# A change to a kernel

A Trainium2 kernel in raw Bass. Each change is traced through the code before it is run; then its result is given, and at the end why.

## The inputs

From the reference program:

~~~python
D_MODEL = 1024
BATCH = 1
SEQ = 512
DEPTH = 2
GRID_W = 64
CTX_LEN = 256
HEAD_DIM = 64
ROPE_BASE = 10000.0
EPS = 1e-6
NEG = -1e30
A_Q_HEADS = D_MODEL // (2 * HEAD_DIM)
A_KV_HEADS = 2
WINDOW = 128
BLOCK = 128
B_DV = 128
B_DK = 64
B_HEADS = D_MODEL // (2 * B_DV)
GATE_RANK = 16
GATE_TAU = 16.0
GLA_CHUNK = 64
C_HEADS = D_MODEL // HEAD_DIM
NA_ROWS = 8
NA_COLS = 16
NA_QCOLS = 16
NA_KCOLS = 32
D_FF = -(-8 * D_MODEL // (3 * 256)) * 256
A_Q = A_Q_HEADS * HEAD_DIM
A_KV = A_KV_HEADS * HEAD_DIM
B_QK = B_HEADS * B_DK
B_V = B_HEADS * B_DV
AB_SIZES = (A_Q, A_KV, A_KV, B_QK, B_QK, B_V, B_V, GATE_RANK, GATE_RANK)
AB_SPLITS = [int(s) for s in np.cumsum(AB_SIZES)[:-1]]
AB_IN = int(sum(AB_SIZES))
AB_OUT = A_Q + B_V
N_EVEN = (DEPTH + 1) // 2
N_ODD = DEPTH // 2
kernel_name = "hybrid_window_gla_natten_dit_block"
_drawn_inputs = setup_inputs
def setup_inputs(seed: int = 0) -> dict:
    key = jax.random.key(seed)
    ks = jax.random.split(key, 24)
    f32 = jnp.float32
    nrm = lambda k, shape, fan_in: jax.random.normal(k, shape, f32) * fan_in ** -0.5
    gain = lambda k, shape: 1.0 + 0.02 * jax.random.normal(k, shape, f32)
    return {
        "x": jax.random.normal(ks[0], (BATCH, SEQ, D_MODEL), f32),
        "c": jax.random.normal(ks[1], (BATCH, D_MODEL), f32),
        "ctx": jax.random.normal(ks[2], (BATCH, CTX_LEN, D_MODEL), f32),
        "c_ctx": jax.random.normal(ks[3], (D_MODEL,), f32),
        "w_mod": 0.5 * nrm(ks[4], (DEPTH, D_MODEL, 6 * D_MODEL), D_MODEL),
        "b_mod": 0.02 * jax.random.normal(ks[5], (DEPTH, 6 * D_MODEL), f32),
        "g_mix_pre": gain(ks[6], (DEPTH, D_MODEL)),
        "g_mix_post": gain(ks[7], (DEPTH, D_MODEL)),
        "g_ffn_pre": gain(ks[8], (DEPTH, D_MODEL)),
        "g_ffn_post": gain(ks[9], (DEPTH, D_MODEL)),
        "w_ffn_in": nrm(ks[10], (DEPTH, D_MODEL, 2 * D_FF), D_MODEL),
        "w_ffn_out": nrm(ks[11], (DEPTH, D_FF, D_MODEL), D_FF),
        "ab_w_in": nrm(ks[12], (N_EVEN, D_MODEL, AB_IN), D_MODEL),
        "ab_w_out": nrm(ks[13], (N_EVEN, AB_OUT, D_MODEL), AB_OUT),
        "a_sink": jax.random.normal(ks[14], (N_EVEN, A_Q_HEADS), f32),
        "gla_gate_f_w": nrm(ks[15], (N_EVEN, GATE_RANK, B_QK), GATE_RANK),
        "gla_gate_f_b": 0.1 * jax.random.normal(ks[16], (N_EVEN, B_QK), f32),
        "gla_gate_b_w": nrm(ks[17], (N_EVEN, GATE_RANK, B_QK), GATE_RANK),
        "gla_gate_b_b": 0.1 * jax.random.normal(ks[18], (N_EVEN, B_QK), f32),
        "gla_norm_g": gain(ks[19], (N_EVEN, B_V)),
        "na_w_in": nrm(ks[20], (N_ODD, D_MODEL, 3 * D_MODEL), D_MODEL),
        "na_w_out": nrm(ks[21], (N_ODD, D_MODEL, D_MODEL), D_MODEL),
        "na_rel_bias": 0.1 * jax.random.normal(ks[22], (N_ODD, C_HEADS, 2 * NA_ROWS - 1, 2 * NA_COLS - 1), f32),
    }
def setup_inputs(seed=0):
    import zlib
    import numpy as np
    out = dict(_drawn_inputs(seed))
    spreads = {}
    factors = {'g_mix_pre': 4.401,
     'g_mix_post': 7.03,
     'g_ffn_pre': 5.18,
     'g_ffn_post': 7.042,
     'a_sink': 64.0,
     'gla_gate_f_b': 5.285,
     'gla_gate_b_b': 6.475,
     'gla_norm_g': 8.0,
     'na_rel_bias': 8.0}
    for name, (base, spread) in spreads.items():
        noise = np.random.default_rng([zlib.crc32(name.encode()), seed]).standard_normal(out[name].shape)
        drawn = base * np.exp(spread * noise) if base else spread * noise
        out[name] = __import__('jax').numpy.asarray(drawn.astype(out[name].dtype))
    for name, factor in factors.items():
        out[name] = (out[name] * factor).astype(out[name].dtype)
    return out
~~~

## The kernel

This version passes the check below. Parts that the changes do not touch are left out, as marked.

~~~python
from contextlib import ExitStack
import numpy as np
import concourse.bass as bass
from concourse import mybir
F32, F32R, BF16 = mybir.dt.float32, mybir.dt.float32r, mybir.dt.bfloat16
ALU, ACT = mybir.AluOpType, mybir.ActivationFunctionType
AX = mybir.AxisListType.X
P = 128
D = 1024
KT = D // P
SEQ, CTX = 512, 256
LT, CT = SEQ // P, CTX // P
NT = LT + CT
TOK = SEQ + CTX
# ... lines 15 to 17 left out
AQ, AKV, BQK, BV, RANK = 512, 128, 256, 512, 16
C_AQ, C_AK, C_AV = 0, AQ, AQ + AKV
C_BQ = C_AV + AKV
C_BK = C_BQ + BQK
C_BV = C_BK + BQK
C_BO = C_BV + BV
AB_IN = C_BO + BV + 2 * RANK
CH = 64
GRID = 64
EPS = 1e-6
NEG = -1e30
SCALE = 0.125
RAW, RING = 3, 3
KEPT = RING
BIAS_ROW = 31
BIAS_HEAD = 15 * BIAS_ROW
BIAS_PAD = 16
# ... lines 35 to 41 stand in the diff
    nf = 16
    inv = (10000.0 ** (-np.arange(nf, dtype=np.float32) / nf)).astype(np.float32)
    t = np.arange(SEQ)
    ang = [(t // GRID).astype(np.float32)[None] * inv[:, None], (t % GRID).astype(np.float32)[None] * inv[:, None]]
    cos, sin = np.zeros((P, SEQ), np.float32), np.zeros((P, SEQ), np.float32)
    for p in range(P):
        a = ang[(p % 64) // 32][p % 16]
        cos[p] = np.cos(a)
# ... lines 50 to 56 left out
    for tile in range(LT):
        qc = 16 * tile + col(np.arange(P))
        cs = np.clip(qc - 8, 0, GRID - 16)[:, None]
        kc = np.concatenate([8 * first + col(np.arange(CH * n)) for first, n in near_runs(tile)])[None]
# ... lines 61 to 65 left out
def weight_units(a):
    units, start = [], {}
    def begin(name):
        start[name] = len(units)
    def fm(w, parts):
        src = w.rearrange("(k p) n -> p k n", p=P)
        units.append([("fm", at, width, src[:, :, c:c + width]) for at, c, width in parts])
    def tm(w, k, parts):
        units.append([("tm", at, width, w[k * P:(k + 1) * P, c:c + width]) for at, c, width in parts])
    def ffn_in(name, l, js):
        begin(name)
        for j in js:
            fm(a["w_ffn_in"][l], [(0, j * P, P)])
            fm(a["w_ffn_in"][l], [(0, DFF + j * P, P)])
    def rows(name, w, ks):
        begin(name)
        for k in ks:
            tm(w, k, [(0, 0, D)])
# ... lines 84 to 93 stand in the diff
    parts += [[(0, C_AQ + 64 * j, 64), (64, C_AQ + 64 * (j + 4), 64)] for j in range(4)]
    for part in parts:
        fm(w, part)
    w = a["ab_w_out"][0]
    for name, n in (("out0L", KT), ("out0C", KT - KEPT)):
        begin(name)
        for k in range(n):
            if k < 4:
                units.append([("top", 0, D, w[64 * k:64 * k + 64]), ("bottom", 0, D, w[64 * k + 256:64 * k + 320])])
            else:
                tm(w, k, [(0, 0, D)])
    for half in range(2):
        ffn_in(("fi0L", half), 0, range(FH * half, FH * half + FH))
        rows(("fo0L", half), a["w_ffn_out"][0], range(FH * half, FH * half + FH))
    ffn_in("fi0C", 0, range(FT))
    rows("fo0C", a["w_ffn_out"][0], range(FT))
# ... lines 110 to 114 left out
    for k in range(KT):
        tm(w, k, [(0, 2 * D, D)])
    begin("v1C")
    for k in range(KT - KEPT):
        tm(w, k, [(0, 2 * D, D)])
    rows("out1L", a["na_w_out"][0], range(KT))
    for half in range(2):
        ffn_in(("fi1L", half), 1, range(FH * half, FH * half + FH))
        rows(("fo1L", half), a["w_ffn_out"][1], range(FH * half, FH * half + FH))
    return units, start
# ... lines 125 to 127 left out
def projection_steps():
    rows = {(0, 0): 3, (0, 1): 3, (1, 0): 2, (1, 1): 2, (2, 0): 2, (2, 1): 2, (3, 0): 2}
    steps, m = {}, 3 * KT
    for at, n in rows.items():
        steps.setdefault(at, []).append(("rows", list(range(m, m + n))))
        m += n
    for at, names in {
            (0, 0): (("z", 2), ("z", 3), ("columns", 2)), (0, 1): (("z", 4), ("z", 5)),
            (1, 1): (("cum", 0), ("cum", 1), ("columns", 3)), (2, 0): (("cum", 2), ("cum", 3), ("cum", 4)),
            (2, 1): (("cum", 5), ("kt", 0), ("kt", 1)), (3, 0): (("kt", 2), ("kt", 3), ("kt", 4)),
            (3, 1): (("kt", 5), ("columns", 4)), (4, 0): (("ds", 0), ("ds", 1)), (4, 1): (("ds", 2), ("ds", 3)),
            (5, 0): (("ds", 4), ("ds", 5)), (5, 1): (("ds", 6), ("ds", 7)), (6, 0): (("ds", 8), ("ds", 9)),
# ... lines 140 to 148 left out
def late_rows():
# ... lines 150 to 154 left out
    steps["v0"] = list(range(2 * KT, 3 * KT))
# ... lines 156 to 168 left out
def key_runs(layer, t, x):
    if layer == 1:
        near, at = [], 2 * P * x
        for first, n in near_runs(t):
            near.append((at, CH * first, CH * n))
            at += CH * n
        return near + [(2 * P, SEQ, CTX)] if x == 0 else [(0, SEQ, CTX)] + near
    runs = []
    for at, u in enumerate(window_keys(t)):
# ... lines 178 to 181 left out
        else:
            runs.append((at * P, u * P, P))
    return runs
def build(nc, a, out):
    units, start = weight_units(a)
    late_steps, late_loads = late_rows()
    n_units = len(units)
    landed_value, count = [], [0] * RAW
    for u, parts in enumerate(units):
        count[u % RAW] += 16 * len(parts)
        landed_value.append(count[u % RAW])
    def unit_width(u):
        return sum(width for layout, _, width, _ in units[u] if layout != "bottom") * {"fm": KT, "four": 4}.get(units[u][0][0], 1)
    def sp(name):
        return start[name]
# ... lines 197 to 200 left out
    by_dve[sp("v0")] = True
    low_no = [sum(x == by_dve[u] for x in by_dve[:u]) for u in range(n_units)]
    with ExitStack() as ctx:
        def sb(name, shape, dt=F32, scope=ctx):
            return scope.enter_context(nc.sbuf_tensor(name, shape, dt))
# ... lines 206 to 216 left out
            sb("before", [P, D], scope=early)
            rel = sb("rel", [P, 2, 8, BIAS_RUN], scope=early)
            on1 = sb("on1", [P, 2 * P], scope=early)
        with ExitStack() as early:
            sb("before_r", [P, 5 * D], scope=early)
            r_tok = sb("r_tok", [P, NT, 2 * RANK], scope=early)
        gate_rows = nc.dram_tensor("gate_rows", (4, 2, D), F32).ap()
# ... lines 224 to 253 left out
        with ExitStack() as s1:
# ... lines 255 to 260 left out
            b_v = sb("b_v", [P, NT, BV], scope=s1)
# ... lines 262 to 264 left out
            r_t = sb("r_t", [33, TOK], scope=s1)
            gw = sb("gw", [33, 2 * BQK], scope=s1)
            a_k = sb("a_k", [P, TOK], scope=s1)
            a_v = sb("a_v", [P, NT, AKV], scope=s1)
# ... lines 269 to 299 left out
        PS = ctx.enter_context(nc.psum_tensor("ps", [P, 8, 512], F32))
        def ps(bank, lo, hi, p0=0, p1=P):
            return PS[p0:p1].rearrange("p b n -> p (b n)")[:, bank * 512 + lo:bank * 512 + hi]
# ... lines 303 to 308 left out
        gl_min, gl_av, r_out, r_turned, r_in, rope_in = map(sem, ("gl_min", "gl_av", "r_out", "r_turned", "r_in", "rope_in"))
# ... lines 310 to 321 left out
        (v_act, v_dve, fe_act, fe_dve, rope_m, rope_done, bo_done, fe1_act) = map(sem, (
            "v_act", "v_dve", "fe_act", "fe_dve", "rope_m", "rope_done", "bo_done", "fe1_act"))
# ... lines 324 to 336 left out
        TM = [("v0", 6), ("out0L", 4), ("out0C", 2), (("fo0L", 0), 4), (("fo0L", 1), 4), ("fo0C", 2), ("v1L", 4),
# ... lines 338 to 353 left out
            if i == tiles - 1:
                eng.wait_ge(w_used, sp(name) + k_units)
            else:
                eng.wait_ge(tm_done, base + i + 1)
        def slot_free(eng, u):
            for n, name in enumerate(("out0C", "v1C")):
                if sp(name) <= u < sp(name) + KEPT:
                    eng.wait_ge(w_again, n * KEPT + u - sp(name) + 1)
# ... lines 362 to 367 stand in the diff
            return (w_lo_dve if by_dve[s] else w_lo_done), low_no[s] + 1
        def gate_load(eng, j):
            eng.wait_ge(gate_out, 16 * (j + 1))
            if j == 1:
                eng.wait_ge(mod_summed, 6)
            if gb_after[j]:
                eng.wait_ge(post_n, gb_after[j])
            else:
                eng.wait_ge(gl_o, NT)
            rows, n = gate_rows[j], 2 if j < 2 else 1
            eng.dma_start(gate_b[:, 0:n], bass.AP(rows.tensor, rows.offset, [[0, P], [D, n], [1, D]]))\
# ... lines 379 to 428 left out
        def in0_rows(i, half):
            return [m for name, x in in0_steps.get((i, half), ()) if name == "rows" for m in x]
# ... lines 431 to 462 left out
        def turned(name, t, k, n):
            dst, src = full_of(name, t)[:, k, :], ps(pre_bank(name, n), k * P, (k + 1) * P)
            if name == "mix1" and t < LT:
                return (dst.rearrange("p (b r c) -> p r b c", b=8, c=8), src.rearrange("p (r b c) -> p r b c", b=8, c=8))
            return dst, src
        def rel_load(g, part=0):
            b, r = divmod(part, 8)
            p = 64 * b + 8 * r
            first = BIAS_PAD + (8 * g + 7) * BIAS_HEAD + (7 - r) * BIAS_ROW - 1 - 8 * b
            first = 2 * BIAS_PAD + 16 * BIAS_HEAD - 1 - (first + BIAS_RUN - 1)
            return rel[p:p + 8, g], bass.AP(a["rel_rev"].tensor, first, [[1, 8], [BIAS_HEAD, 8], [1, BIAS_RUN]])
# ... lines 474 to 515 left out
        def _(sync):
# ... lines 517 to 519 left out
            for name in ("g_mix_pre", "g_mix_post", "g_ffn_pre", "g_ffn_post", "gla_norm_g"):
                src = a[name].rearrange("l (r n) -> (l r) n", n=P)
                n = src.shape[0]
                sync.dma_start(par_rows[at:at + n, 1, :], src).then_inc(par_in, 16)
                at += n
            for src in (a["c"].rearrange("b (r n) -> (b r) n", n=P), a["c_ctx"].rearrange("(r n) -> r n", n=P)):
                sync.dma_start(par_rows[at:at + KT, 1, :], src).then_inc(par_in, 16)
# ... lines 527 to 530 left out
            for u, parts in enumerate(units):
                if u in (sp("v0") + 1, sp("v0") + 2):
                    first = KT + 4 * (u - sp("v0") - 1)
                    for m in range(first, first + 4):
                        mod_load(sync, m)
                if u == sp("v0") + RAW:
                    for dst, src in ((mask_in[:, 0:LT * 2 * P], a["k_near"]), (mask_in[:, LT * 2 * P:], a["k_window"]),
                                     (tri[:].rearrange("p a n -> p (a n)"), a["k_tri"])):
                        sync.dma_start(dst, src).then_inc(consts_in, 16)
                if u == sp("v0") + RAW + 2:
# ... lines 541 to 550 left out
                if u == sp("in0") + 11:
                    sync.wait_ge(gl_q, NT)
                    sync.wait_ge(gl_k, NT)
                    for dst, src in ((cos, a["k_cos"]), (sin, a["k_sin"])):
                        sync.dma_start(dst, src).then_inc(rope_in, 16)
# ... lines 556 to 560 left out
                for layout, at, width, src in parts:
# ... lines 562 to 569 left out
                    sync.dma_start(dst, src).then_inc(landed[u % RAW], 16)
# ... lines 571 to 575 left out
        def _(pool):
# ... lines 577 to 582 left out
            def feed(s):
                while fed[0] <= s:
                    if not by_dve[fed[0]]:
                        low_part(pool, fed[0])
                    fed[0] += 1
# ... lines 588 to 640 left out
            for p, (t, g, f) in enumerate(PAIRS[1]):
# ... lines 642 to 657 left out
                if p < 4:
                    if p == 0:
                        pool.wait_ge(pre_xs, PRE["mix1"] + NT)
                    pool.wait_ge(v_act, NT + LT)
                    u, rows = (2, 0, 3, 1)[p], slice(0, 64) if p % 2 == 0 else slice(64, P)
                    pool.wait_ge(at_b, 2 * (p + 1))
                    pool.tensor_copy(v_mix[rows, p // 2, :], c_v[rows, u, :]).then_inc(v_mixed, 1)
# ... lines 665 to 680 left out
        def _(act):
            fed = [0]
            junk_written = []
            def square(src, ssq, done, value, into=junk):
                if junk_written:
                    act.wait_ge(*junk_written.pop())
                act.activation(into[:, 0:src.shape[1]], src, ACT.Square, accum_out=ssq).then_inc(done, 1)
                junk_written.append((done, value))
            def feed(s):
                while fed[0] <= min(s, n_units - 1):
                    u = fed[0]
                    width = unit_width(u)
                    act.wait_ge(landed[u % RAW], landed_value[u])
                    slot_free(act, u)
                    act.activation(w_hi[:, u % RING, 0:width], w_raw[:, u % RAW, 0:width],
                                   ACT.Copy).then_inc(w_hi_done, 1)
                    fed[0] += 1
            def mod_copy(b):
# ... lines 699 to 704 left out
                act.activation(row_place(b), ps(mod_bank(b), 0, 256), ACT.Copy).then_inc(mod_copied, 1)
# ... lines 706 to 721 left out
            def pre_round(name, i, tiles):
# ... lines 723 to 725 left out
                act.activation(tile_of(h_hi, name, t), full_tile(name, t), ACT.Copy).then_inc(pre_hi, 1)
            def post_square(name, i, k_units=None):
                n = POST[name] + i
                if k_units is None:
                    act.wait_ge(post_y, n_y[name] + i + 1)
                    src = y_half[:, i, :]
                else:
                    wait_tm(act, tm_name[name], i, k_units)
                    src = ps(tm_bank(name, i), 0, D)
                square(src, ssq_post[:, n:n + 1], post_ssq, n + 1)
            def gate_store(j):
# ... lines 737 to 740 left out
                act.activation(tri[0:2 * KT, 0, :], ps(GATE_BANK[j], 0, P, 0, 2 * KT), ACT.Copy).then_inc(gate_copied, 1)
# ... lines 742 to 744 left out
            def ffn_in(name, n_js, width, hooks=None, in_front=None):
                s, f0 = sp(name), FI[name]
                for j in range(n_js):
# ... lines 748 to 758 left out
                    act.activation(hid_hi[:, j * width:(j + 1) * width], hid_f[:, f % 2, 0:width], ACT.Copy)\
# ... lines 760 to 765 left out
            def attention(layer, meanwhile):
                pairs, q0, c0 = PAIRS[layer], PAIR0[layer], CHUNK0[layer]
                prob = (prob0, prob1)[layer]
                def evacuate(p):
# ... lines 770 to 773 left out
                    act.activation(turned_probs(layer, p)[:, 0, 0:m], ps(4, 0, m), ACT.Copy).then_inc(at_ea, 1)
                    if s_cols(layer, p) > m:
                        act.wait_ge(at_t5, fifths(layer, p))
                        act.activation(turned_probs(layer, p)[:, :, m:m + P],
                                       ps(4, 0, 2 * P).rearrange("p (x n) -> p x n", x=2), ACT.Copy).then_inc(at_e5, 1)
# ... lines 779 to 786 left out
                def inverse_rows(c):
# ... lines 788 to 790 left out
                    act.activation(mixed_out(layer), ps(6 + (c0 + c) % 2, 2 * P, 4 * P), ACT.Copy).then_inc(at_rc, 1)
                def high(c):
                    t, g, f = pairs[2 * c]
                    src = mixed_out(layer).rearrange("p (f n) -> p f n", f=2)
                    act.wait_ge(at_on, c0 + c + 1)
                    if layer == 0:
                        act.activation(h_hi[:, f:f + 2, t * P:(t + 1) * P], src, ACT.Copy).then_inc(at_hi, 1)
                        return
                    for i in range(2):
                        dst, order = group_out(layer, t, g, f + i)
                        last = act.activation(dst(h_hi), order(src[:, i]), ACT.Copy)
# ... lines 802 to 821 left out
            act.dma_start(gw[0:RANK, 0:BQK], a["gla_gate_f_w"][0]).then_inc(gw_in, 16)
            act.dma_start(gw[RANK:2 * RANK, BQK:], a["gla_gate_b_w"][0]).then_inc(gw_in, 16)
            act.dma_start(gw[2 * RANK:, 0:BQK], a["gla_gate_f_b"]).then_inc(gw_in, 16)
            act.dma_start(gw[2 * RANK:, BQK:], a["gla_gate_b_b"]).then_inc(gw_in, 16)
# ... lines 826 to 829 left out
            def take_turned(i):
                act.wait_ge(pre_tr, i + 1)
                act.activation(x_t[:, 0:4, i * P:(i + 1) * P],
                               ps(pre_bank("mix0", i), 0, 4 * P).rearrange("p (k n) -> p k n", k=4),
                               ACT.Copy).then_inc(pre_half, 1)
# ... lines 835 to 840 left out
            feed(sp("v0"))
# ... lines 842 to 845 left out
            for k in range(KT):
                if k == KT // 2:
                    mod_copy(1)
                if k in (0, KT // 2):
                    act.wait_ge(mod_done, 1 if k == 0 else 2)
                    act.wait_ge(*(mod_half, 1) if k == 0 else (mod_der, 1))
                for lc, cols in enumerate((slice(0, SEQ), slice(SEQ, TOK))):
                    last = act.activation(h_hi[:, k, cols], x_t[:, k, cols], ACT.Identity,
                                          bias=mod_col[:, 0, lc, k:k + 1], scale=pre_a[:, 0, lc, k:k + 1])
# ... lines 855 to 864 stand in the diff
                lat, con = ps(2 * (i % 2), 0, SEQ), ps(2 * (i % 2) + 1, 0, CTX)
                if i >= 8:
                    dst = a_k if i == 8 else a_q[:, i - 9]
                    act.activation(dst[:, SEQ:], con, ACT.Copy).then_inc(fe_act, 1)
                    return
                if i < 2:
                    dst, fn, scale = b_k[:, i], ACT.Copy, 1.0
                    if i == 0:
                        act.wait_ge(masks_done, 1)
                elif i < 4:
                    dst, fn, scale = b_q[:, i - 2], ACT.Copy, SCALE
# ... lines 876 to 879 left out
            def gla_decay(n):
                t = GLA_TILES[n]
                act.wait_ge(gl_cum, n + 1)
                src = ps((4, 5, 4, 5, 6, 4)[n], 0, 512).rearrange("p (m n) -> p m n", m=4)
                act.activation(qg[:, :, t * P:(t + 1) * P], src, ACT.Exp, scale=1.0 / 16).then_inc(gl_eq, 1)
                act.activation(kg[:, :, t * P:(t + 1) * P], src, ACT.Exp, scale=-1.0 / 16).then_inc(gl_ek, 1)
# ... lines 886 to 952 left out
            ffn_in("fi0C", FT, CTX, hooks, in_front)
# ... lines 954 to 959 left out
            for i in range(16):
# ... lines 961 to 969 left out
                if i < KT:
                    act.activation(c_q[:, i, :], ps(bank, 0, SEQ), ACT.Copy, scale=SCALE).then_inc(fe1_act, 1)
# ... lines 972 to 976 left out
                else:
                    act.activation(c_k[:, i - KT, 0:SEQ], ps(bank, 0, SEQ), ACT.Copy)
                    act.activation(c_k[:, i - KT, SEQ:], ps(bank + 1, 0, CTX), ACT.Copy).then_inc(fe1_act, 1)
            def layer1_values(name, tiles, n):
                for i, t in enumerate(tiles):
                    wait_tm(act, name, i, n)
                    act.activation(c_v[:, t, :], ps(tm_bank(name, i), 0, D), ACT.Copy).then_inc(v_act, 1)
# ... lines 984 to 1014 left out
        def _(dve):
# ... lines 1016 to 1046 left out
            def post_norm(name, i, t, k_units=None):
                n, lc = POST[name] + i, int(t >= LT)
                src = ps(tm_bank(name, i), 0, D) if k_units else y_half[:, i, :]
# ... lines 1050 to 1068 left out
            def modulation(b):
# ... lines 1070 to 1073 left out
                rows = ps(column_bank(b), 0, 256).rearrange("p (j g v) -> p v g j", j=2, g=4)[:, 0:2]
# ... lines 1075 to 1104 left out
            def feed(s):
                while fed[0] <= s:
                    if by_dve[fed[0]]:
                        low_part(dve, fed[0])
                    fed[0] += 1
# ... lines 1110 to 1128 left out
            def attention(layer):
# ... lines 1130 to 1188 left out
                def low(c):
                    t, g, f = pairs[2 * c]
                    src = mixed_out(layer).rearrange("p (f n) -> p f n", f=2)
                    dve.wait_ge(at_hi, c0 + c + 1)
                    if layer == 0:
                        cols = slice(t * P, (t + 1) * P)
                        dve.tensor_tensor(h_lo[:, f:f + 2, cols], src, h_hi[:, f:f + 2, cols].bitcast(F32),
                                          ALU.subtract).then_inc(at_lo, 1)
                        return
                    for i in range(2):
                        dst, order = group_out(layer, t, g, f + i)
                        last = dve.tensor_tensor(dst(h_lo), order(src[:, i]), dst(h_hi).bitcast(F32), ALU.subtract)
# ... lines 1201 to 1216 left out
            dve.memset(r_t[32:33, :], 1.0)
# ... lines 1218 to 1232 left out
            feed(sp("v0"))
            def modulation_half(h):
                dve.wait_ge(mod_turned, h + 1)
                rows = ps(column_bank(h), 0, 256).rearrange("p (j g v) -> p v g j", j=2, g=4)[:, 0:2]
                for b in range(2):
# ... lines 1238 to 1240 left out
                    last = dve.tensor_tensor(mod_col[:, b, :, cols].rearrange("p v (g j) -> p v g j", j=2),
                                             rows[:, :, 2 * b:2 * b + 2], bias.rearrange("p v (g j) -> p v g j", j=2), ALU.add)
# ... lines 1243 to 1249 left out
            def modulate(k):
                if k >= 2:
                    dve.wait_ge(x_lo, k - 1)
                for lc, cols in enumerate((slice(0, SEQ), slice(SEQ, TOK))):
# ... lines 1254 to 1272 left out
                if k == 1:
                    modulated_low(0)
                if k < KT:
                    modulate(k)
                if k > 1 and k != KT // 2:
                    modulated_low(k - 1)
            dve.wait_ge(consts_in, 16 * 3)
            dve.tensor_copy(window_b[:], mask_in[:, LT * 2 * P:])
# ... lines 1281 to 1294 stand in the diff
                dve.tensor_scalar(kg_t[:, n, :], z, 0.0, None, ALU.min).then_inc(gl_min, 1)
                dve.wait_ge(gl_min, n + 1)
                dve.scalar_tensor_tensor(la[:, n, :], kg_t[:, n, :], 2.0, z, ALU.mult, ALU.subtract)\
                    .then_inc(gl_abs, 1)
            def gla_keys(n):
                t = GLA_TILES[n]
                cols = slice(t * P, (t + 1) * P)
                dve.wait_ge(gl_eq, n + 1)
# ... lines 1303 to 1313 left out
            def gla_state(i):
# ... lines 1315 to 1326 left out
                for d, chunk in enumerate((f_order[i], b_order[i])):
# ... lines 1328 to 1446 left out
            ffn_in("fi0C", FT, CTX, hooks)
# ... lines 1448 to 1481 left out
        def _(pe):
            readers = {}
            def claim(*banks):
                for b in banks:
                    for s, v in readers.pop(b, ()):
                        pe.wait_ge(s, v)
            def read_by(banks, *who):
                for b in banks:
                    readers[b] = who
# ... lines 1491 to 1570 left out
            def modulation_rows(todo):
                for m in todo:
# ... lines 1573 to 1582 left out
                    if k == KT - 1:
                        read_by((bank,), (mod_copied, b + 1))
            def modulation_sum(b):
                bank = mod_bank(b)
                claim(bank)
                pe.wait_ge(small_done, 4)
                pe.wait_ge(mod_acc, sums_done(KT * (b + 1) - 1))
                for lane in range(lanes(b)):
                    for g in range(4):
                        mm = pe.matmul(ps(bank, 0, 256, 32 * g, 32 * g + 32), one_hot[:, 1 - lane:33 - lane],
                                       sum_place(b, lane)[:, 256 * g:256 * g + 256], start=lane == 0,
                                       stop=lane == lanes(b) - 1, skip_group_check=True)
                mm.then_inc(mod_summed, 1)
                read_by((bank,), (mod_copied, b + 1))
            def modulation_columns(b):
                bank = column_bank(b)
                claim(bank)
# ... lines 1600 to 1603 left out
                read_by((bank,), (mod_done, b + 1))
            def pre_turn(name, tiles):
                for i in tiles:
                    n = PRE[name] + i
                    b = pre_bank(name, n)
                    claim(b, b + 1)
# ... lines 1610 to 1613 left out
                    read_by((b, b + 1), (pre_full, n + 1), (pre_half, n + 1))
            def gate_turn(j):
                bank = GATE_BANK[j]
                claim(bank)
# ... lines 1618 to 1620 left out
                read_by((bank,), (gate_copied, j + 1))
            def ffn_in(name, n_js, col0, width, hooks=None, halves=None):
                s, f0 = sp(name), FI[name]
                for j in range(n_js):
                    f = f0 + j
                    if j == 0 and halves:
                        for half in range(2):
                            pe.wait_ge(pre_lo, PRE[halves] + (half + 1) * LT // 2)
                            for up in range(2):
                                bank = 2 * (f % 2) + up
                                if half == 0:
                                    claim(bank)
                                at, n = half * width // 2, width // 2
                                fm_unit(s + up, [(ps(bank, at, at + n), col0 + at, n)], half == 1)
                                read_by((bank,), (ff_full, f + 1) if up else (ff_silu, f + 1))
                        continue
                    for up in range(2):
                        bank = 2 * (f % 2) + up
                        claim(bank)
                        fm_unit(s + 2 * j + up, [(ps(bank, 0, width), col0, width)])
                        read_by((bank,), (ff_full, f + 1) if up else (ff_silu, f + 1))
                    if hooks and j in hooks:
                        hooks[j]()
            def ffn_out(name, fi, n_units, tiles, width, base, tail=0):
                f0 = FI[fi]
                hid = {"hi": hid_hi, "lo": hid_lo}
# ... lines 1647 to 1650 left out
            def attention(layer, start):
                pairs, q0, c0 = PAIRS[layer], PAIR0[layer], CHUNK0[layer]
                prob = (prob0, prob1)[layer]
                def scores(p):
# ... lines 1655 to 1657 left out
                    claim(*banks[0], *banks[1])
# ... lines 1659 to 1661 left out
                    for i in range(len(runs[0])):
                        for x in range(2):
                            rows = slice(64 * x, 64 * x + 64)
                            if layer == 0:
                                q, kk = a_q[rows, f, t * P:(t + 1) * P], a_k[rows]
                            else:
                                q, kk = c_q[rows, 4 * g + f, t * P:(t + 1) * P], c_k[rows, 4 * g + f]
# ... lines 1669 to 1673 left out
                    for x in range(2):
                        read_by(banks[x], (at_r, 2 * (q0 + p) + x + 1))
# ... lines 1676 to 1681 left out
                def turns(p):
                    n = s_cols(layer, p) // P
                    for x in range(2):
                        pe.wait_ge(at_p, 2 * (q0 + p) + x + 1)
                        claim(4 + x)
# ... lines 1687 to 1689 left out
                    read_by((4,), (at_ea, q0 + p + 1))
                    read_by((5,), (at_eb, q0 + p + 1))
                    if n > 4:
                        claim(4)
# ... lines 1694 to 1696 left out
                        read_by((4,), (at_e5, fifths(layer, p)))
                def value_tile(p, x, j):
                    t, g, f = pairs[p]
                    if layer == 0:
                        return a_v[:, window_keys(t)[j], 64 * x:64 * x + 64]
# ... lines 1702 to 1706 left out
                def values(p):
                    t, g, f = pairs[p]
                    bank, at = 6 + (c0 + p // 2) % 2, P * (p % 2)
                    if p % 2 == 0:
                        claim(bank)
# ... lines 1712 to 1725 left out
                def norms(c):
# ... lines 1727 to 1735 left out
                    read_by((bank,), (at_on, c0 + c + 1))
# ... lines 1737 to 1752 left out
            read_by((6, 7), (par_done, 1))
# ... lines 1754 to 1761 left out
            claim(7)
            keep_busy(7, 3)
            modulation_columns(0)
            keep_busy(7, 8)
            def v0_part(k, unit, at, width, first, done, place):
                pe.wait_ge(*(x_lo, k + 1) if k < KT - 1 else (pre_lo, NT))
                split_ready(unit)
                w = {"hi": w_hi[:, unit % RING], "lo": w_lo[:, unit % RING]}
                for t in range(NT):
                    if first and k == 0:
# ... lines 1772 to 1804 stand in the diff
                if n == 0:
                    pe.wait_ge(gw_in, 64)
                    pe.wait_ge(r_in, 1)
                pe.matmul(ps(bank, 0, 512), r_t[:, t * P:(t + 1) * P], gw[:], start=True, stop=True).then_inc(gl_z, 1)
                read_by((bank,), (gl_abs, n + 1))
            def gla_cum(n):
                bank = (4, 5, 4, 5, 6, 4)[n]
                claim(bank)
# ... lines 1813 to 1817 left out
                read_by((bank,), (gl_ek, n + 1))
            def gla_keys(n):
                bank, t = (5, 6, 4, 5, 6, 4)[n], GLA_TILES[n]
                claim(bank)
# ... lines 1822 to 1825 left out
                read_by((bank,), (gl_ktc, n + 1))
            def gla_change(i):
                claim(4 + i % 2, 6 + i % 2)
                if i == 0:
                    pe.wait_ge(gl_ktc, NT)
                for hh in range(2):
                    for m in range(4):
                        bank = 4 + 2 * (m // 2) + i % 2
                        chunk = (f_order, b_order)[m // 2][i]
                        t, rows = chunk // 2, slice(64 * (chunk % 2), 64 * (chunk % 2) + 64)
                        head = 2 * (m % 2) + hh
                        mm = pe.matmul(ps(bank, (m % 2) * P, (m % 2 + 1) * P, 64 * hh, 64 * hh + 64),
                                       kg_t[rows, t, m * P + 64 * hh:m * P + 64 * hh + 64],
                                       b_v[rows, t, head * P:(head + 1) * P], start=True, stop=True)
                mm.then_inc(gl_ds, 1)
                read_by((4 + i % 2, 6 + i % 2), (gl_u, i + 1))
            def gla_scores(t):
                claim(4, 5)
# ... lines 1844 to 1846 left out
                for d in range(2):
                    for h in range(4):
                        m, rows = 2 * d + h // 2, slice(64 * (h % 2), 64 * (h % 2) + 64)
                        mm = pe.matmul(ps(4 + h % 2, (2 * d + h // 2) * P, (2 * d + h // 2 + 1) * P), kg[rows, m, cols],
                                       qg[rows, m, cols], start=True, stop=True)
                mm.then_inc(gl_att, 1)
                read_by((4, 5), (gl_ways, t + 1))
            def gla_out(t):
                claim(6, 7)
# ... lines 1856 to 1858 left out
                for h in range(4):
                    mm = pe.matmul(ps(6 + h % 2, (h // 2) * P, (h // 2 + 1) * P),
                                   att_m[:, 0, h * P:(h + 1) * P], b_v[:, t, h * P:(h + 1) * P],
                                   start=h < 2, stop=False, skip_group_check=True)
                mm.then_inc(gl_av, 1)
                for d in range(2):
                    for half in range(2):
                        chunk = 2 * t + half
                        i = (f_order, b_order)[d].index(chunk)
                        for h in range(4) if i else ():
                            m, rows = 2 * d + h // 2, slice(64 * (h % 2), 64 * (h % 2) + 64)
                            mm = pe.matmul(ps(6 + h % 2, (h // 2) * P, (h // 2 + 1) * P, 64 * half, 64 * half + 64),
                                           qg[rows, m, chunk * CH:(chunk + 1) * CH], state[rows, i - 1, m, :],
                                           start=False, stop=d == 1, skip_group_check=True)
                mm.then_inc(gl_o, 1)
                read_by((6, 7), (gl_on, t + 1))
            def gla_turn(t):
                pe.wait_ge(gl_on, t + 1)
                claim(4)
# ... lines 1878 to 1880 left out
                read_by((4,), (gl_full, t + 1))
            gla = {"z": gla_z, "cum": gla_cum, "kt": gla_keys, "ds": gla_change, "scores": gla_scores, "out": gla_out,
                   "turn": gla_turn, "rows": modulation_rows, "columns": modulation_columns}
# ... lines 1884 to 1888 left out
            for i in range(13):
                bl = 2 * (i % 2)
                claim(bl, bl + 1)
                fm_unit(sp("in0") + i, [(ps(bl, 0, SEQ), 0, SEQ), (ps(bl + 1, 0, CTX), SEQ, CTX)],
                        middle=lambda: in0_step(i, 0))
                read_by((bl, bl + 1), (fe_act, i + 1), *([(fe_dve, i - 7)] if i >= 8 else []))
                in0_step(i, 1)
            gate_turn(0)
            claim(7)
            keep_busy(7, 6)
            attention(0, lambda first: first())
# ... lines 1900 to 1904 left out
            for i in range(LT):
                b = tm_bank("out0L", i)
                read_by((b, b + 1), (post_n, POST["out0L"] + i + 1))
            tm_product("out0C", KT - KEPT, h_act, C_TILES, two_halves("out0C"), before=lambda i: claim(4 + 2 * i, 5 + 2 * i),
                       after=lambda k: pre_turn("ffn0L", [OUT0_TURNS[k]]) if k in OUT0_TURNS else None, kept="out0L")
            for i in range(CT):
                read_by((4 + 2 * i, 5 + 2 * i), (post_n, POST["out0C"] + i + 1))
            ffn_in(("fi0L", 0), FH, 0, SEQ, {1: lambda: pre_turn("ffn0C", range(CT)),
                                             7: lambda: modulation_sum(5), 8: lambda: modulation_columns(5),
                                             9: lambda: gate_turn(1), 10: lambda: modulation_sum(6)},
                   "ffn0L")
            ffn_out(("fo0L", 0), ("fi0L", 0), FH, L_TILES, SEQ, 0, tail=2)
            for i in range(LT):
                b = tm_bank(("fo0L", 0), i)
                read_by((b, b + 1), (half_done, i + 1))
            ffn_in(("fi0L", 1), FH, 0, SEQ, {0: lambda: modulation_columns(6), 1: lambda: modulation_sum(7),
                                             2: lambda: modulation_columns(7), 3: lambda: modulation_sum(8),
                                             4: lambda: modulation_columns(8), 5: lambda: gate_turn(2),
                                             6: lambda: modulation_sum(9), 7: lambda: modulation_columns(9),
                                             10: lambda: modulation_sum(10)})
            ffn_out(("fo0L", 1), ("fi0L", 1), FH, L_TILES, SEQ, 0, tail=2)
            for i in range(LT):
                b = tm_bank(("fo0L", 1), i)
                read_by((b, b + 1), (post_y, i + 1))
            hooks = {2: lambda: modulation_columns(10)}
            hooks |= {9 + 3 * i: (lambda i=i: pre_turn("mix1", [i])) for i in range(LT)}
            ffn_in("fi0C", FT, SEQ, CTX, hooks)
            ffn_out("fo0C", "fi0C", FT, C_TILES, CTX, LT)
            for i in range(CT):
                read_by((2 * i, 2 * i + 1), (post_n, POST["fo0C"] + i + 1))
            pe.wait_ge(pre_lo, PRE["mix1"] + LT)
            for i in range(16):
                bank = qk_bank(i)
                if i < KT:
                    claim(bank)
                    outs = [(ps(bank, 0, SEQ), 0, SEQ)]
                else:
                    claim(bank, bank + 1)
                    pe.wait_ge(pre_lo, PRE["mix1"] + NT)
                    outs = [(ps(bank, 0, SEQ), 0, SEQ), (ps(bank + 1, 0, CTX), SEQ, CTX)]
                fm_unit(sp("qk1") + i, outs)
                read_by((bank,) if i < KT else (bank, bank + 1), (fe1_act, i + 1))
# ... lines 1947 to 1949 left out
            for i in range(LT):
                b = tm_bank("v1L", i)
                read_by((b, b + 1), (v_act, NT + i + 1))
            pe.wait_ge(fe1_act, 16)
            def context_values(first_scores):
                tm_product("v1C", KT - KEPT, h_act, C_TILES, two_halves("v1C"), before=claim_tile("v1C"),
                           after=lambda k: first_scores() if k == 5 else None, kept="v1L")
                for i in range(CT):
                    read_by((4 + 2 * i, 5 + 2 * i), (v_act, NT + LT + i + 1))
            attention(1, context_values)
            def out1_between(i, k):
                if (i, k) == (LT - 1, KT - RING):
                    read_by((0, 1), (post_n, POST["out1L"] + 1))
# ... lines 1963 to 1966 left out
            for i in range(1, LT):
                read_by((2 * i, 2 * i + 1), (post_n, POST["out1L"] + i + 1))
            for i in range(1, LT):
                claim(2 * i, 2 * i + 1)
                keep_busy(2 * i, 5)
                pre_turn("ffn1L", [i])
            ffn_in(("fi1L", 0), FH, 0, SEQ, {6: lambda: modulation_sum(11), 7: lambda: modulation_columns(11),
                                             8: lambda: gate_turn(3)}, "ffn1L")
            ffn_out(("fo1L", 0), ("fi1L", 0), FH, L_TILES, SEQ, 0, tail=2)
            for i in range(LT):
                b = tm_bank(("fo1L", 0), i)
                read_by((b, b + 1), (half_done, LT + i + 1))
# ... lines 1979 to 1996 left out
~~~

## The check

Each version is built for the chip and then run in the instruction-level simulator with its race detector on. The run must end, and the outputs must be finite and agree with the reference within bounds. A version can fail by a data race, a semaphore race, a deadlock, NaN or inf, wrong values, a read of memory that it has not written, or a refusal by the build. The simulator fills memory that was never written with NaN and refuses most reads of bytes that still belong to an earlier tile.

## Change 1, to the kernel above

~~~diff
--- before.py
+++ after.py
@@ -35,7 +35,9 @@
 BIAS_RUN = 7 * BIAS_ROW + 48
 L_TILES, C_TILES = list(range(LT)), list(range(LT, NT))
 UNIT = 1024
-VR = AKV + 2 * RANK
+V1 = 432
+V2 = BV - V1
+VR = V2 + AKV + 2 * RANK
 def near_runs(t):
     return {0: [(0, 4)], LT - 1: [(2 * t, 2), (2 * t - 2, 2)]}.get(t, [(2 * t, 3), (2 * t - 1, 1)])
 def constants():
@@ -84,10 +86,10 @@
     w = a["ab_w_in"][0]
     begin("v0")
     for k in range(0, KT, 2):
-        units.append([("tm", BV * i, BV, w[(k + i) * P:(k + i + 1) * P, C_BV:C_BV + BV]) for i in range(2)])
+        units.append([("tm", V1 * i, V1, w[(k + i) * P:(k + i + 1) * P, C_BV:C_BV + V1]) for i in range(2)])
     for k in range(0, KT, 4):
         src = w[k * P:(k + 4) * P].rearrange("(k p) n -> p k n", p=P)
-        units.append([("four", at, n, src[:, :, c:c + n]) for at, c, n in ((0, C_AV, AKV), (AKV, AB_IN - 2 * RANK, 2 * RANK))])
+        units.append([("four", at, n, src[:, :, c:c + n]) for at, c, n in ((0, C_BV + V1, V2), (V2, C_AV, AKV), (V2 + AKV, AB_IN - 2 * RANK, 2 * RANK))])
     begin("in0")
     parts = [[(0, c + j * P, P)] for c, n in ((C_BK, 2), (C_BQ, 2), (C_BO, 4)) for j in range(n)]
     parts += [[(0, C_AK, P)]]
@@ -362,6 +364,7 @@
                     return
             if u >= RING:
                 eng.wait_ge(w_used, u - RING + 1)
+        V0_BANKS = (6, 7, 2)
         def qk_bank(i):
             return 6 + i if i < 2 else 2 * (i % 2)
         def low_ready(s):
@@ -855,10 +858,11 @@
                 last.then_inc(*(x_hi, 1) if k < KT - 1 else (pre_hi, NT))
                 if k in (1, 3):
                     feed(sp("v0") + 1 + k // 2)
-            feed(sp("in0") + 1)
+            feed(sp("in0") - 1)
             for t in range(NT):
                 act.wait_ge(*(tm_done, t + 1) if t < NT - 1 else (w_used, sp("v0") + KT // 2))
-                act.activation(b_v[:, t, :], ps(t, 0, BV), ACT.Copy).then_inc(v_act, 1)
+                act.activation(b_v[:, t, 0:V1], ps(t, 0, V1), ACT.Copy).then_inc(v_act, 1)
+            feed(sp("in0") + 1)
             mod_copy(2)
             def in0_unit(i):
                 act.wait_ge(w_used, sp("in0") + i + 1)
@@ -1281,14 +1285,15 @@
             dve.tensor_copy(near_b[:].rearrange("p t n -> p (t n)"), mask_in[:, 0:LT * 2 * P]).then_inc(masks_done, 1)
             add_rows("v0")
             dve.wait_ge(w_used, sp("v0") + KT // 2 + 2)
-            rows = [ps(6 + b, 0, 3 * VR).rearrange("p (t n) -> p t n", t=3) for b in range(2)]
-            for b in range(2):
-                dve.tensor_copy(r_tok[:, 3 * b:3 * b + 3, :], rows[b][:, :, AKV:VR]).then_inc(r_out, 1)
-            for b in range(2):
-                dve.tensor_copy(a_v[:, 3 * b:3 * b + 3, :], rows[b][:, :, 0:AKV]).then_inc(v_dve, 1)
+            rows = [ps(bank, 0, 2 * VR).rearrange("p (t n) -> p t n", t=2) for bank in V0_BANKS]
+            for b in range(3):
+                dve.tensor_copy(r_tok[:, 2 * b:2 * b + 2, :], rows[b][:, :, V2 + AKV:VR]).then_inc(r_out, 1)
             dve.wait_ge(r_turned, 1)
-            dve.tensor_copy(r_t[0:32, 0:SEQ], ps(6, 0, SEQ, 0, 32))
-            dve.tensor_copy(r_t[0:32, SEQ:], ps(2, 0, CTX, 0, 32)).then_inc(r_in, 1)
+            dve.tensor_copy(r_t[0:32, 0:SEQ], ps(0, 0, SEQ, 0, 32))
+            dve.tensor_copy(r_t[0:32, SEQ:], ps(1, 0, CTX, 0, 32)).then_inc(r_in, 1)
+            for b in range(3):
+                dve.tensor_copy(b_v[:, 2 * b:2 * b + 2, V1:], rows[b][:, :, 0:V2])
+                dve.tensor_copy(a_v[:, 2 * b:2 * b + 2, :], rows[b][:, :, V2:V2 + AKV]).then_inc(v_dve, 1)
             def gla_z(n):
                 z = ps(4 + n % 2, 0, 512)
                 dve.wait_ge(gl_z, n + 1)
@@ -1772,33 +1777,34 @@
                         claim(t)
                     for x, y in (("hi", "hi"), ("hi", "lo"), ("lo", "hi")):
                         mm = pe.matmul(place(t), h_act(x, k, t), w[y][:, at:at + width],
-                                       start=k == 0 and (x, y) == ("hi", "hi") and (first or t in (0, 3)),
+                                       start=k == 0 and (x, y) == ("hi", "hi") and (first or t % 2 == 0),
                                        stop=k == KT - 1 and x == "lo", skip_group_check=True)
                     if first and k == KT - 1 and t < NT - 1:
                         mm.then_inc(tm_done, 1)
                 if done:
                     mm.then_inc(w_used, 1)
             for k in range(KT):
-                v0_part(k, sp("v0") + k // 2, BV * (k % 2), BV, True, k % 2 == 1, lambda t: ps(t, 0, BV))
+                v0_part(k, sp("v0") + k // 2, V1 * (k % 2), V1, True, k % 2 == 1, lambda t: ps(t, 0, V1))
                 if k < 2:
                     modulation_rows(range(KT + 4 * k, KT + 4 * k + 4))
                 if k == 2:
                     modulation_columns(1)
-            claim(6, 7)
+            for t in range(NT):
+                read_by((t,), (v_act, t + 1))
+            claim(*V0_BANKS)
             for k in range(KT):
                 v0_part(k, sp("v0") + KT // 2 + k // 4, VR * (k % 4), VR, False, k % 4 == 3,
-                        lambda t: ps(6 + t // 3, t % 3 * VR, (t % 3 + 1) * VR))
+                        lambda t: ps(V0_BANKS[t // 2], t % 2 * VR, (t % 2 + 1) * VR))
+            for i, bank in enumerate(V0_BANKS):
+                read_by((bank,), (v_dve, i + 1))
+            modulation_sum(2)
+            pe.wait_ge(r_out, 3)
+            claim(0, 1)
             for t in range(NT):
-                read_by((t,), (v_act, t + 1))
-            read_by((6, 7), (v_dve, 2))
-            modulation_sum(2)
-            pe.wait_ge(r_out, 2)
-            claim(2, 6)
-            for t in range(NT):
-                mm = pe.matmul(ps(*(6, t * P, (t + 1) * P) if t < LT else (2, (t - LT) * P, (t - LT + 1) * P), 0, 32),
+                mm = pe.matmul(ps(*(0, t * P, (t + 1) * P) if t < LT else (1, (t - LT) * P, (t - LT + 1) * P), 0, 32),
                                r_tok[:, t, :], ident[:], start=True, stop=True)
             mm.then_inc(r_turned, 1)
-            read_by((2, 6), (r_in, 1))
+            read_by((0, 1), (r_in, 1))
             def gla_z(n):
                 bank, t = 4 + n % 2, GLA_TILES[n]
                 claim(bank)
~~~

### Trace

1. The diff, in order:
 - Constants: `V1 = 432`, `V2 = 80`, `VR = 80 + 128 + 32 = 240` (was 160).
 - `weight_units`: "tm" units become two parts of 432. "four" units gain a third part, so widths are 80, 128 and 32.
 - `V0_BANKS = (6, 7, 2)` is new.
 - ACT: `feed(sp("in0") - 1)` comes before the evacuations and `feed(sp("in0") + 1)` after. Each evacuation covers `b_v[:, t, 0:V1]`.
 - DVE: three `r_tok` copies (`r_out` to 3), the wait on `r_turned`, `r_t` from banks 0 and 1, then three pairs of `b_v[..., V1:]` and `a_v` copies (`v_dve` to 3).
 - PE: new widths and start rule, claims and `read_by` moved, and the turn of `r_tok` moved from banks 6 and 2 to 0 and 1.

2. Weight slots. `unit_width` gives 2 × 432 = 864 for a "tm" unit and 240 × 4 = 960 for a "four" unit, both under `UNIT = 1024`. The "tm" slices `V1 * (k % 2)` match the destinations `V1 * i`. The "four" offsets 0, 80 and 208 tile 240 columns, and PE reads `VR * (k % 4)`, last slice 720 to 960. Their DMA destination lines are left out. `landed_value` adds `16 * len(parts)`, so the third part counts as 48 without a hand-written constant.

3. PSUM widths. The first product writes 432 of 512 fp32 in banks 0 to 5. The second writes tile pairs at 0:240 and 240:480, inside one bank. Tiles 0 and 1 go to bank 6, 2 and 3 to bank 7, 4 and 5 to bank 2.

4. Does the second tile of a bank accumulate on stale data? At k = 0, t = 0 issues hi·hi with `start=True`, since `t % 2 == 0`. By the Trainium skill's PSUM page, this clears the whole bank's bits over the written quadrants. Then t = 1 writes disjoint columns without start, finds clear bits and overwrites. At t = 2 and t = 4 the same happens in banks 7 and 2. Later trips add. MATMULs run in program order, so no start comes after a neighbour's first write. The numbers hold.

5. Bank 2 holds tile 2 of the first product. The moved `read_by((t,), (v_act, t + 1))` now precedes `claim(*V0_BANKS)`, so PE waits for `v_act >= 3` before overwriting it. Earlier readers of 6 and 7 are popped by the same claim. This ordering is explicit.

6. Does that wait close a cycle with ACT? With the six v0 units numbered 0 to 5 from `sp("v0")`, `feed(sp("in0") - 1)` ends at unit 5, which needs `w_used` to reach 3 counted from there. PE gives that at k = 5 of the first product, with no dependence on `v_act`. Then t = 0 to 4 wait for `tm_done` and t = 5 for the fourth v0 unit, incremented at k = 7. The later feed of units 6 and 7 needs counts 4 and 5; count 5 comes at k = 3 of the second product, after evacuation. Keeping the old feed in front would have closed the cycle; the moved line avoids it. Units 4 and 5 are rounded before `v_act`, so the second product has its high parts.

7. DVE evacuation. It waits for `w_used, sp("v0") + KT // 2 + 2`, all six units. `rows[b]` is [P, 2, 240]: columns 208:240 fit `r_tok` [P, 2, 32], 0:80 fit `b_v[..., 432:]`, 80:208 fit `a_v` [P, 2, 128]. All are PSUM fp32 to SBUF copies, legal for VectorE. PE waits `r_out >= 3`, matching three increments.

8. Turn of `r_tok`. Four latent tiles fill 512 columns of bank 0 and two context tiles 256 of bank 1. `claim(0, 1)` waits on `v_act` 1 and 2. DVE reads the same banks after `r_turned`. The next user, in0 unit 0, claims 0 and 1, whose reader is `(r_in, 1)`. DVE increments `r_in` before the `b_v`/`a_v` pairs and needs nothing further from PE in between.

9. The `a_v` copies now follow the `r_turned` wait. Can PE wait for `v_dve` before issuing the turn? Between `read_by((bank,), (v_dve, i + 1))` and the turn stand `modulation_sum(2)` and `claim(0, 1)`. The latter does not touch 6, 7 or 2. `modulation_sum(2)` does `claim(mod_bank(2))`. If that bank were 6, 7 or 2, PE would wait for `v_dve`, DVE for `r_turned`, and the turn sits behind it: a hang. The definition of `mod_bank` is left out. The call stands ahead of the wait on `r_out`, where it can fill the DVE's copying time, which suits a bank free by then, but that does not prove its number. This remains open.

10. Who orders the new writer of `b_v[..., V1:]` with its readers? `gla_change` and `gla_out` read on PE. Before that, in0 unit 1 claims banks 2 and 3, and bank 2's reader is `(v_dve, 3)`. The third increment sits on the `a_v` copy behind the last `b_v` copy on DVE, a strict FIFO queue. `gla_change` also waits for `gl_ktc` at NT, which reports later DVE work. ACT's columns are covered by `claim` on bank 3 (`v_act` 4), at in0 unit 1 at the latest, and on 4 and 5 (`v_act` 5 and 6) by `gla_z`. `a_v`, read in attention, is covered by the same `v_dve` 3.

11. Does a stale threshold of 2 on `v_dve` matter? Any such PE wait after in0 unit 1 would be redundant, since `v_dve` 3 is already passed. Waits on other engines are not visible among the printed lines.

12. SBUF aliasing: `r_tok` lives in the early scope and keeps its size. DVE writes to `b_v` and `a_v` come after `r_turned`, hence after PE's reads of `r_tok`; ACT's `b_v` writes cover a subset of the former columns under the same waits. `r_t` gets rows 0 to 31 before `gla_z` via `r_in`, and row 32 by the unchanged memset.

13. Weighing. Widths, start bits, counts and the reordered feed are consistent, and the turn was moved off the banks whose evacuation now comes later. The riskiest new access is bank 2's reuse, closed by `claim(*V0_BANKS)` behind the moved `read_by`. The remaining hazard is a hang if `mod_bank(2)` names 6, 7 or 2; no printed line shows that. The forecast is a pass, with deadlock as the main alternative.

Verdict before the run: it passes the check (chance of passing: 68 in 100).

### Result

The version passed the check. It also gave the right result on a Trainium2 chip.

## Why change 1 passed

A near version deadlocked:

~~~text
DeadlockException: Deadlock detected!
simulate(): machine quiescent with 24 timeline(s) still parked — deadlock:
  core 0 I-1002: parked on SemWait { wait: SyncWait { sync_type: semaphore, id: 141, ant_name: Some("w_hi_done"), wait_mode: sem_ge_imm, wait_value: Some(8), wait_reg: None }, receive_overhead_ns: 8 }
  core 0 I-156: parked on SemWait { wait: SyncWait { sync_type: semaphore, id: 141, ant_name: Some("w_hi_done"), wait_mode: sem_ge_imm, wait_value: Some(8), wait_reg: None }, receive_overhead_ns: 0 }
[cut]
~~~

From that version to this one:

~~~diff
--- before.py
+++ after.py
@@ -859,8 +859,9 @@
                 if k in (1, 3):
                     feed(sp("v0") + 1 + k // 2)
-            feed(sp("in0") + 1)
+            feed(sp("in0") - 1)
             for t in range(NT):
                 act.wait_ge(*(tm_done, t + 1) if t < NT - 1 else (w_used, sp("v0") + KT // 2))
                 act.activation(b_v[:, t, 0:V1], ps(t, 0, V1), ACT.Copy).then_inc(v_act, 1)
+            feed(sp("in0") + 1)
             mod_copy(2)
             def in0_unit(i):
~~~

The change is most exposed at bank 2. `V0_BANKS = (6, 7, 2)` makes the second product reuse a bank of the first, so `claim(*V0_BANKS)`, behind the moved `read_by((t,), (v_act, t + 1))`, makes PE wait for `v_act >= 3`. ACT must then evacuate before any feed that needs the second product. `feed(sp("in0") - 1)` stops at the sixth v0 unit, whose slot needs `w_used` 3 (k = 5 of the first product). `feed(sp("in0") + 1)` now follows the evacuations.

The near version fed through `sp("in0") + 1` first. Counting from `sp("v0")` as 0, that is unit 7. `slot_free` asks for `w_used >= 5`, and the fifth increment comes at k = 3 of the second product. PE is held at the claim by `v_act`, which ACT increments only after its feed. Unit 7 would give the eighth `w_hi_done`; both printed instructions wait for value 8. They are likely Pool's low part of unit 7 and the sync engine's load of unit 10; the printed lines do not name ACT's and PE's own waits, so that pair is inferred.

Before the change the same early feed was harmless: the second product claimed only 6 and 7 and needed no `v_act`. The deciding rule is in the code.

The trace in hindsight. Step 6 decided it: it traced units 6 and 7 to `w_used` 4 and 5 and said the old feed "would have closed the cycle", which the near run confirms in the simulator. One slip, in step 2: "the third part counts as 48". One part adds 16; the three parts together add 48. The conclusion there is unaffected. Step 9 rested on the left-out `mod_bank`. Had `mod_bank(2)` been 6, 7 or 2, PE would wait on `v_dve` ahead of the turn that DVE needs, so the pass settles that it is none of these. Step 2's unseen DMA destinations and step 11's unseen waits on other engines also caused no failure in these runs.

To carry over. When a product is moved into a PSUM bank whose evacuation another engine must first do, check that this engine issues the evacuation before any operand feed that waits for that product's own progress.
